# A change to a kernel

A Trainium2 kernel in raw Bass. Each change is traced through the code before it is run; then its result is given, and at the end why.

## The inputs

From the reference program:

~~~python
D_MODEL = 1024
BATCH = 1
SEQ = 256
DEPTH = 1
HEAD_DIM = 64
NSA_HEADS = 8
NSA_GROUPS = 2
NSA_REP = NSA_HEADS // NSA_GROUPS
CMP_BLOCK = 32
CMP_STRIDE = 16
CMP_HIDDEN = 256
SEL_BLOCK = 64
SEL_TOPK = 16
NSA_WINDOW = 512
NSA_QBLOCK = 128
SWA_HEADS = 8
SWA_KV_HEADS = 2
SWA_REP = SWA_HEADS // SWA_KV_HEADS
SWA_WINDOW = 128
SWA_QBLOCK = 128
D_FF = 4 * D_MODEL
NUM_BUCKETS = 32
MAX_DISTANCE = 1024
N_BIAS_HEADS = NSA_HEADS + SWA_HEADS
RMS_EPS = 1e-6
NSA_Q_DIM = NSA_HEADS * HEAD_DIM
NSA_KV_DIM = NSA_GROUPS * HEAD_DIM
SWA_Q_DIM = SWA_HEADS * HEAD_DIM
SWA_KV_DIM = SWA_KV_HEADS * HEAD_DIM
IN_SIZES = (NSA_Q_DIM,) + (NSA_KV_DIM,) * 6 + (3 * NSA_HEADS, SWA_Q_DIM, SWA_KV_DIM, SWA_KV_DIM, D_MODEL, D_MODEL)
IN_DIM = int(sum(IN_SIZES))
IN_OFFSETS = tuple(int(o) for o in np.cumsum(IN_SIZES)[:-1])
EPS = 1e-6
POOL_WINDOWS = (2, 4, 8, 16)
POOL_GROUPS = 4
POOL_WIDTH = D_MODEL // 2
POOL_GROUP_DIM = POOL_WIDTH // POOL_GROUPS
DN_HEADS = 8
CONV_WIDTH = 4
def setup_inputs(seed=0):
    out = dict(first_inputs(seed))
    for name, value in second_inputs(seed + 1).items():
        if name != "x":
            out[name + "_2"] = value
    return out
def setup_inputs(seed=0):
    import zlib
    import numpy as np
    out = dict(_drawn_inputs(seed))
    spreads = {}
    factors = {'attn_sinks': 6.288, 'dn_norm_w_2': 4.043, 'ffn_norm_w_2': 2.957}
    for name, (base, spread) in spreads.items():
        noise = np.random.default_rng([zlib.crc32(name.encode()), seed]).standard_normal(out[name].shape)
        drawn = base * np.exp(spread * noise) if base else spread * noise
        out[name] = jnp.asarray(drawn.astype(out[name].dtype))
    for name, factor in factors.items():
        out[name] = (out[name] * factor).astype(out[name].dtype)
    return out
~~~

## The kernel

This version passes the check below. Parts that the changes do not touch are left out, as marked.

~~~python
import math
import numpy as np
import concourse.bass as bass
from concourse import mybir
from concourse.alu_op_type import AluOpType as ALU
F32 = mybir.dt.float32
F32R = mybir.dt.float32r
U32 = mybir.dt.uint32
ACT = mybir.ActivationFunctionType
AX = mybir.AxisListType.X
P = 128
SEQ = 256
TT = SEQ // P
D = 1024
KC = D // P
# ... lines 16 to 18 left out
N_CMP = (SEQ - CMP_BLOCK) // CMP_STRIDE + 1
D_FF = 4 * D
EPS = 1e-6
# ... lines 22 to 24 left out
CONV_TAPS = 4
# ... lines 26 to 32 left out
RING = 3
# ... lines 34 to 37 left out
CONST = {}
# ... lines 39 to 44 left out
N_CONST = _c
FIRST_CONST = P + 33
_c = 0
PARAM = {}
# ... lines 49 to 56 left out
SPLIT_SLABS = ((0, "q_nsa", "features"), (1, "k_att", "features"), (2, "v_att", "rows"), (3, "q_swa", "features"),
# ... lines 58 to 60 left out
    + tuple((31 + s, f"qkv{s}", "features") for s in range(6))
OUT_HALF = 18
MLP_HALF = OUT_HALF + 4
# ... lines 64 to 70 stand in the diff
def t5_bucket_bounds():
    first = list(range(16))
    for b in range(16, 32):
        first.append(math.ceil(16 * 64 ** ((b - 16) / 16) - 1e-6))
    return first
def shape_constants():
    out = np.zeros((P, N_CONST), np.float32)
    def put(name, a):
        lo, n = CONST[name]
        out[:, lo:lo + n] = np.asarray(a, np.float32).reshape(-1, n)
# ... lines 81 to 110 left out
def build(nc, x, consts, params, gains, weights, keys_in, experts, out):
# ... lines 112 to 117 left out
    cst = sb("constants", [P, N_CONST])
    par = sb("parameters", [P, N_PARAM])
    ring = sb("weight_ring", [P, RING, SLAB])
    h_tok = sb("residual", [P, TT, D])
    uT = sb("normed_T", [P, KC, SEQ])
    gain_bc = sb("gain_rows", [P, 2, D])
    stat = sb("norm_stats", [P, 3, 8, 16])
    WORK = 30240
    work = sb("work", [P, WORK])
# ... lines 127 to 129 left out
    def C(name):
        lo, n = CONST[name]
        return cst[:, lo:lo + n]
    def PR(name):
        lo, n = PARAM[name]
        return par[:, lo:lo + n]
    def view(tensor, lo, *dims):
        n = int(np.prod(dims))
        names = [f"d{i}" for i in range(len(dims))]
        v = tensor[:, lo:lo + n]
        if len(dims) == 1:
            return v
        return v.rearrange(f"p ({' '.join(names)}) -> p {' '.join(names)}",
                           **{a: s for a, s in zip(names[1:], dims[1:])})
# ... lines 144 to 152 left out
    u_hi = split_part("mlp_in_hi", "normed_T", 0, [P, KC, SEQ])
    u_lo = split_part("mlp_in_lo", "work", 16384, [P, KC, SEQ])
# ... lines 155 to 158 left out
    q_nsa = view(work, 9216, 4, SEQ)
    q_swa = view(work, 10240, 4, SEQ)
    k_att = view(work, 11264, 3, SEQ)
# ... lines 162 to 166 left out
    o_nsa_T = view(work, 16384, 4, SEQ)
    o_swa_T = view(work, 10240, 4, SEQ)
    gate_a = view(work, 18432, KC, SEQ)
# ... lines 170 to 176 stand in the diff
    cmp_rep = view(work, 28928, 2, HEADS, 16)
    cmp_k = view(work, 29184, 16)
    cmp_scores = view(work, 29200, TT, HEADS, 16)
    cmp_pT = view(work, 29456, TT, P)
    cmp_v = view(work, 29712, 8, 64)
    sq_junk = work[:, 28672:28672 + 1024]
    pre = view(work, 0, 24, 260)
    X = view(work, 0, UNITS, P)
# ... lines 185 to 211 left out
    wT_q = [view(work, lo, HEADS, 4, CHUNK) for lo in (16480, 2048)]
    dn_T = z_T
    dn_up_at = (8288, 26208, None, 20576)
# ... lines 215 to 221 stand in the diff
    key_scores = view(work, 6144, 8, 2, N_KEYS)
    keys = view(work, 14432, 16, N_KEYS)
    dot_junk = view(work, 16480, D)
# ... lines 225 to 227 left out
    slots = [view(work, lo, 2 * D) for lo in (20480, 22528, 24576, 26624, 4096, 10240, 8192)] \
        + [cst[:, mixer_constants:mixer_constants + 2 * D], view(work, 12288, 2 * D)] \
        + [ring[:, r, half * 2 * D:(half + 1) * 2 * D] for r in (0, 1, 2) for half in range(2)] \
        + [uT[:, :, :].rearrange("p k n -> p (k n)"), view(work, 2048, 2 * D), view(work, 14432, 2 * D)]
# ... lines 232 to 288 left out
    def S(name):
        if name not in sems:
            sems[name] = nc.alloc_semaphore(name)
        return sems[name]
    bank_full = [nc.alloc_semaphore(f"bank{b}_full") for b in range(8)]
    bank_free = [nc.alloc_semaphore(f"bank{b}_free") for b in range(8)]
    slab_in = [nc.alloc_semaphore(f"slab{r}_loaded") for r in range(RING)]
    slot_in = [nc.alloc_semaphore(f"expert_slot{s}_loaded") for s in range(len(slots))]
# ... lines 297 to 299 left out
    def full(eng, name, bank=0):
        b, n = filled[name, bank]
        eng.wait_ge(bank_full[b], n)
        return psum[:, b, :]
    def freeing(eng):
        def free(ins, name, bank=0):
            b, n = filled[name, bank]
            ins.then_inc(bank_free[b], 1)
            eng.wait_ge(bank_free[b], n)
        return free
    signalled = {}
    def landed(eng, name):
        signalled[name] = signalled.get(name, 0) + 1
        eng.wait_ge(S(name), signalled[name])
# ... lines 314 to 321 stand in the diff
        return 2 * (n // 4) + n % 2, n % 4 // 2
    ATT = ((0, 1), (1, 1), (2, 1), (0, 0), (1, 0), (2, 0))
    def groups(n):
# ... lines 325 to 328 left out
    places = [n % RING for n in range(DN_UP)] + [None, None, 0, 1, 2, 2, 2, 2]
# ... lines 330 to 347 left out
    def half_views(h):
        n, name, cut = SPLIT_SLABS[h // 2]
        kcs = 4 if name == "mlp_out" else KC
        hi = w_hi[HI_PLACES[h]][:, :].rearrange("p (k n) -> p k n", k=KC if cut == "features" else kcs // 2)
        loaded, low = (t[:, n % RING, :].rearrange("p (k n) -> p k n", k=kcs) for t in (ring, w_lo))
        if cut == "features":
            part = slice((h % 2) * 256, (h % 2) * 256 + 256)
            return loaded[:, :, part], low[:, :, part], hi
        part = slice((h % 2) * kcs // 2, (h % 2 + 1) * kcs // 2)
        return loaded[:, part, :], low[:, part, :], hi
# ... lines 358 to 366 left out
    with block as block:
        @block.tensor
        def _(pe):
# ... lines 370 to 372 left out
            def open_bank(name, i=0):
                while next_bank[0] in held_banks:
                    next_bank[0] = (next_bank[0] + 1) % 8
                b = next_bank[0]
                next_bank[0] = (b + 1) % 8
                if fills[b]:
                    pe.wait_ge(bank_free[b], fills[b])
                fills[b] += 1
                filled[name, i] = (b, fills[b])
                return psum[:, b, :]
            def close_bank(ins, name, i=0):
                ins.then_inc(bank_full[filled[name, i][0]], 1)
            def take_slab():
                n = slab_n[0]
                slab_n[0] += 1
                pe.wait_ge(slab_in[places[n]], 16 * slab_loads(n))
                return ring[:, places[n], :]
            def slab_read(name, i=0):
                slab_last.append(filled[name, i])
            def mm(o, l, r, start=True, stop=True):
                return nc.tensor.matmul(o, l, r, start=start, stop=stop)
            ident = C("ident")
            def transposes(name, src, n_banks=4, norm=None, scale=None):
                banks = [open_bank(name, i) for i in range(n_banks)]
                for t in range(TT):
                    if norm is not None:
                        pe.wait_ge(S("normed_ready"), TT * norm + t + 1)
                    for i in range(n_banks):
                        for a in range(2):
                            c = 2 * i + a
                            o, rows = banks[i][:, a * SEQ + t * P:a * SEQ + (t + 1) * P], src[:, t, c * P:(c + 1) * P]
                            ins = nc.tensor.transpose(o, rows, ident) if scale is None else mm(o, rows, scale[:, t, :])
                        if t == TT - 1:
                            close_bank(ins, name, i)
            def feature_major(name, moving, kcs, groups=4, after=None, between=None):
                w = take_slab().rearrange("p (k n) -> p k n", k=kcs)
                n_banks = (groups + 1) // 2
                for i in range(n_banks):
                    ps = open_bank(name, i)
                    for a in range(min(2, groups - 2 * i)):
                        f = (2 * i + a) * P
                        for k in range(kcs):
                            if after and i == a == 0 and k % 2 == 0:
                                drained(pe, after, k // 2)
                            ins = mm(ps[:, a * SEQ:(a + 1) * SEQ], w[:, k, f:f + P], moving[:, k, :], k == 0, k == kcs - 1)
                    close_bank(ins, name, i)
                    if between:
# ... lines 420 to 435 stand in the diff
                mm(o, l_hi, r_hi, start, False)
                mm(o, l_hi, r_lo, False, False)
                return mm(o, l_lo, r_hi, False, stop)
            def split_features(name, groups=4, after=None, src=(u_hi, u_lo), between={}):
                for i in range(2):
                    if 2 * i in between:
                        between[2 * i]()
                    hi, lo = take_half()
                    ps = open_bank(name, i)
                    for a in range(min(2, groups - 2 * i)):
                        if a and 2 * i + a in between:
                            between[2 * i + a]()
                        f = slice(a * P, (a + 1) * P)
                        for k in range(KC):
                            if after and i == a == 0 and k % 2 == 0:
                                drained(pe, after, k // 2)
                            ins = three(ps[:, a * SEQ:(a + 1) * SEQ], hi[:, k, f], lo[:, k, f], src[0][:, k, :], src[1][:, k, :],
# ... lines 453 to 458 stand in the diff
                    hi, lo = take_half()
                    if mixed:
                        pe.wait_ge(S("mixed_ready"), 2 * part + 2)
                    for t in range(TT):
                        tok = slice(t * P, (t + 1) * P)
                        for k in range(KC // 2):
                            c = part * KC // 2 + k
                            ins = three(banks[t][:, 0:width], src_hi[:, c, tok], src_lo[:, c, tok], hi[:, k, 0:width], lo[:, k, 0:width],
                                        c == 0, c == KC - 1)
                        if part:
# ... lines 469 to 476 stand in the diff
            for table in range(2):
# ... lines 478 to 484 stand in the diff
                width = (t + 1) * P
                per = 512 // width
                q = q_nsa if br < 2 else q_swa
                for b in range(att_banks(t)):
                    ps = open_bank(f"scores{n}", b)
                    for a in range(per):
                        h = b * per + a
                        g, j = h // 4, h % 4
                        ins = mm(ps[:, a * width:(a + 1) * width], q[g * HD:(g + 1) * HD, j, t * P:(t + 1) * P],
                                 k_att[g * HD:(g + 1) * HD, br, 0:width])
# ... lines 495 to 517 left out
            for i in range(2):
                drained(pe, "q_nsa", i)
                drained(pe, "k_att", i)
# ... lines 521 to 627 left out
            for j in range(16):
                hi, lo = take_half()
# ... lines 630 to 809 left out
            def dn_up(j, t, parts=range(2)):
                pe.wait_ge(S(f"dn_up{j}_loaded"), 16)
# ... lines 812 to 835 left out
            def expert_in_T(t):
                pe.wait_ge(S("normed_ready"), TT * 3 + t + 1)
# ... lines 838 to 940 left out
        def _(dve):
            free = freeing(dve)
            chained = [0]
            V = nc.vector
            def settle(ins):
# ... lines 946 to 966 stand in the diff
                landed(dve, "normed_ready")
            def branch_gain(name, bank, t, half, gain):
                cols = slice(half * 512, (half + 1) * 512)
                ps = full(dve, name, bank)
                dve.wait_ge(S("norm_squares"), (6 if name == "mlp_out" else 0) + bank + 1)
                settle(V.tensor_tensor(branch_out[:, t, cols], ps, gain[:, cols], ALU.mult))
            def add_branch(n, name, banks, t):
                rstd_done(dve, n, t)
                for half in range(2):
                    cols = slice(half * 512, (half + 1) * 512)
                    free(V.scalar_tensor_tensor(out=h_tok[:, t, cols], in0=branch_out[:, t, cols], scalar=stat[:, 2, n, t:t + 1],
                                                in1=h_tok[:, t, cols], op0=ALU.mult, op1=ALU.add), name, banks[half])
            def drain_T_low(name, gain):
                g = PR(gain)
                for i in range(4):
                    ps = full(dve, name, i)
                    dve.wait_ge(S("u_hi_ready"), i + 1)
                    for a in range(2):
                        c = 2 * i + a
                        last = V.scalar_tensor_tensor(out=u_lo[:, c, :], in0=ps[:, a * SEQ:(a + 1) * SEQ], scalar=g[:, c:c + 1],
                                                      in1=u_hi[:, c, :].bitcast(F32), op0=ALU.mult, op1=ALU.subtract)
# ... lines 988 to 1017 stand in the diff
                per = 512 // width
                s = scores[:, 0:HEADS * width].rearrange("p (h k) -> p h k", k=width)
                table = 0 if br < 2 else 1
                if t and br != 1:
                    dve.wait_ge(S(f"toeplitz{table}_loaded"), 16)
                if n:
                    full(dve, f"probs_T{n - 1}", att_banks(ATT[n - 1][1]) - 1)
                for b in range(att_banks(t)):
                    ps = full(dve, f"scores{n}", b)
                    free(V.tensor_tensor(s[:, b * per:(b + 1) * per, :], ps.rearrange("p (h k) -> p h k", k=width),
                                         toeplitz[:, table, b * per:(b + 1) * per, 0:width][:, :, ::-1], ALU.add), f"scores{n}", b)
# ... lines 1029 to 1043 left out
            def att_combine(n):
# ... lines 1045 to 1047 left out
                dst = o_swa[:, t, :] if br == 2 else (o_nsa[:, t, :] if br == 0 else o_tmp)
# ... lines 1049 to 1053 left out
            def drain_cmp_in():
                for kv in range(2):
                    ps = full(dve, "cmp_kv", kv).rearrange("p (g m c l) -> p g m c l", g=2, c=8, l=2)
                    for lp in range(2):
                        rows = slice(lp * HD, (lp + 1) * HD)
                        for a in range(2):
                            for g in range(2):
                                dst = cmp_in[rows, kv, a * 8:(a + 1) * 8, g * 16:g * 16 + N_CMP]
                                last = V.tensor_copy(dst, ps[rows, g, a:a + N_CMP, :, lp].transpose([0, 2, 1]))
                    free(last, "cmp_kv", kv)
                    V.tensor_copy(cmp_in[:, kv, :, 15], PR("pos_k" if kv == 0 else "pos_v")).then_inc(S("cmp_in_ready"), 1)
# ... lines 1065 to 1075 left out
            for kv in range(2):
                drained(dve, "cmp_hid", kv)
                dve.wait_ge(S("cmp_act_zero"), 1)
                for jh in range(2):
                    hv = cmp_hid[:, kv, jh, :].rearrange("p (g n) -> p g n", g=2)
                    av = cmp_act[:, kv, jh, :].rearrange("p (g n) -> p g n", g=2)
                    last = V.tensor_scalar(av[:, :, 0:N_CMP], hv[:, :, 0:N_CMP], cmp_hid[:, kv, jh, 15:16], None, ALU.add)
                last.then_inc(S("cmp_pre_ready"), 1)
# ... lines 1084 to 1087 left out
            for jh in range(2):
                for g in range(2):
                    last = V.tensor_copy(cmp_rep[:, jh, g * 4:(g + 1) * 4, :],
                                         bc(cmp_act[:, 1, jh, g * 16:(g + 1) * 16], [P, 4, 16], 1))
            last.then_inc(S("cmp_rep_ready"), 1)
# ... lines 1093 to 1108 left out
            V.tensor_tensor(sv, sv, bc(cmp_max, [P, TT, HEADS, 16], 3), ALU.subtract).then_inc(S("cmp_shifted_ready"), 1)
# ... lines 1110 to 1118 left out
            for t in range(TT):
# ... lines 1120 to 1123 left out
                V.tensor_tensor(o_nsa[:, t, :], o_nsa[:, t, :], o_tmp, ALU.add).then_inc(S("o_nsa_ready"), 1)
# ... lines 1125 to 1133 left out
            for i in range(4):
# ... lines 1135 to 1140 left out
                V.tensor_tensor(mixed_lo[:, c, :], mixed_T[:, c, :], mixed_hi[:, c, :].bitcast(F32), ALU.subtract).then_inc(S("mixed_ready"), 1)
# ... lines 1142 to 1151 left out
            for s in range(8):
                for i in range(2):
# ... lines 1154 to 1156 left out
                    settle(V.tensor_tensor(hid, hid, hid, ALU.mult))
                    settle(V.tensor_copy(hidden_hi[:, f:f + 2, :], hid))
                    V.tensor_tensor(hidden_lo[:, f:f + 2, :], hid, hidden_hi[:, f:f + 2, :].bitcast(F32), ALU.subtract)\
# ... lines 1160 to 1162 left out
                branch_gain("mlp_out", half, 0, half, gain_bc[:, 1, :])
            add_branch(3, "mlp_out", (0, 1), 0)
            for half in range(2):
# ... lines 1166 to 1172 stand in the diff
            for i in range(4):
                ps = full(dve, "mix2_T", i)
                dve.wait_ge(S("u_hi_ready"), 4 + i + 1)
                c = slice(2 * i, 2 * i + 2)
                settle(V.tensor_tensor(uT[:, c, :], ps.rearrange("p (a n) -> p a n", a=2), bc(g_mix2[:, c], [P, 2, SEQ], 2), ALU.mult))
                free(V.tensor_tensor(u2_lo[:, c, :], uT[:, c, :], u2_hi[:, c, :].bitcast(F32), ALU.subtract), "mix2_T", i)
            cw = PR("conv_w").rearrange("p (c j) -> p c j", j=CONV_TAPS)
            def conv(s):
                for i in range(2):
# ... lines 1182 to 1184 left out
                    for a in range(2):
                        last = V.tensor_scalar(post[:, c + a, :], ps[:, a * SEQ:(a + 1) * SEQ], cw[:, c + a, CONV_TAPS - 1:CONV_TAPS], None, ALU.mult)
                    free(last, f"qkv{s}", i)
                    drained(dve, f"qkv{s}", i)
                for j in range(CONV_TAPS - 1):
                    for a in range(4):
                        c = 4 * s + a
                        last = V.scalar_tensor_tensor(out=post[:, c, :], in0=pre[:, c, j:j + SEQ], scalar=cw[:, c, j:j + 1],
# ... lines 1193 to 1195 left out
                last.then_inc(S("conv_ready"), 1)
# ... lines 1197 to 1237 left out
            V.tensor_tensor(win_b[:, :, 16:272], win_b[:, :, 16:272], xa[:, :, 16:272], ALU.subtract).then_inc(S("pooled_ready"), 1)
# ... lines 1239 to 1244 left out
            V.tensor_tensor(k_dec, g_last, g_cum, ALU.subtract).then_inc(S("k_dec_log_ready"), 1)
# ... lines 1246 to 1261 left out
            for G in range(4):
# ... lines 1263 to 1266 left out
                for a in range(4):
                    last = V.scalar_tensor_tensor(out=Dm[:, 4 * G + a, :], in0=ps[:, a, :], scalar=beta_r2[:, t, h0 + a:h0 + a + 1],
# ... lines 1269 to 1306 left out
            for c in range(N_CHUNKS):
                t, r = c // 2, (c % 2) * CHUNK
                rows = slice(r, r + CHUNK)
                for hg in range(2):
                    u = slice(t * HEADS + hg * 4, t * HEADS + hg * 4 + 4)
                    if c > 0:
                        ps = full(dve, f"o{c}", hg).rearrange("p (a n) -> p a n", a=4)
                        V.tensor_tensor(v_tok[rows, u, :], v_tok[rows, u, :], ps[rows, :, :], ALU.subtract).then_inc(S("new_values_ready"), 1)
                        landed(dve, "new_values_ready")
                if c < N_CHUNKS - 1:
                    for hg in range(2):
                        hs = slice(hg * 4, hg * 4 + 4)
                        ps = full(dve, f"kv{c}", hg).rearrange("p (a n) -> p a n", a=4)
                        if c == 0:
                            last = V.tensor_copy(state[:, hs, :], ps)
# ... lines 1322 to 1345 left out
            V.tensor_scalar(stat[:, 1, 5, :], stat[:, 0, 5, :], 1.0 / P, EPS, ALU.mult, ALU.add).then_inc(S("variance_ready"), 1)
# ... lines 1347 to 1356 left out
            for t in range(TT):
                u = slice(t * HEADS, (t + 1) * HEADS)
                V.tensor_tensor(o_tok[:, u, :], o_tok[:, u, :], bc(stat[:, 2, 5, u], [P, HEADS, P], 2), ALU.mult).then_inc(S("o_normed_ready"), 1)
# ... lines 1360 to 1362 left out
            def gate_outputs(t):
                for i in range(2):
                    ps = full(dve, "dn_T", 2 * t + i).rearrange("p (a c n) -> p a c n", a=4, c=2)
                    z = z_T[:, 4 * i:4 * i + 4, t * P:(t + 1) * P].rearrange("p a (c n) -> p a c n", c=2)
                    for c in range(2):
                        last = V.scalar_tensor_tensor(out=z[:, :, c, :], in0=ps[:, :, 1 - c, :], scalar=PR("dn_norm"), in1=z[:, :, c, :],
# ... lines 1369 to 1376 left out
            def add_dn(j, t):
# ... lines 1378 to 1381 left out
                V.tensor_tensor(mixed2_T[:, f, tok], mixed2_T[:, f, tok], gate_b2[:, f, tok], ALU.add).then_inc(S("mixed2_ready"), 1)
# ... lines 1383 to 1385 left out
            def add_mixer(t, half):
                ps = full(dve, "mix_out", half * TT + t)
                cols = slice(half * 512, (half + 1) * 512)
# ... lines 1389 to 1391 left out
                if half:
                    ins.then_inc(S("normed_ready"), 1)
# ... lines 1394 to 1403 left out
            def route(n, stage):
# ... lines 1405 to 1428 left out
                elif stage == 6:
# ... lines 1430 to 1432 left out
                    for h in range(2):
                        last = V.tensor_tensor(hot[:, h, :, :], bc(pos_f[:, h, :], [P, 16, 16], 2), bc(C("iota"), [P, 16, 16], 1), ALU.is_equal)
                    chain(last)
                else:
                    for h in range(2):
                        last = V.tensor_tensor(hot[:, h, :, :], hot[:, h, :, :], bc(top_f[:, h, :], [P, 16, 16], 1), ALU.mult)
                    chain(last)
                    chain(V.reduce_sum(picked, hot, AX))
                    V.scalar_tensor_tensor(out=expert[:, par, :], in0=picked[:, 0, :], scalar=float(N_KEYS), in1=picked[:, 1, :],
                                           op0=ALU.mult, op1=ALU.add).then_inc(S("routed"), 1)
                    landed(dve, "routed")
            def dot(n, i):
# ... lines 1445 to 1448 left out
                V.tensor_tensor_reduce(out=dot_junk, in0=xn[:, t, :], in1=slots[expert_slot[m]][:, 0:D], scale=1.0, scalar=0.0,
                                       op0=ALU.mult, op1=ALU.add, accum_out=dots[:, n % UNIT_BUFS, i:i + 1]).then_inc(S("dots_done"), 1)
# ... lines 1451 to 1460 left out
            def add_experts(t, half):
# ... lines 1462 to 1465 left out
                cols = slice(half * 512, (half + 1) * 512)
# ... lines 1467 to 1469 left out
            def finish(t):
                rstd_done(dve, 7, t)
                for half in range(2):
                    cols = slice(half * 512, (half + 1) * 512)
                    V.scalar_tensor_tensor(out=result[:, t, cols], in0=h_tok[:, t, cols], scalar=stat[:, 2, 7, t:t + 1],
                                           in1=gain_bc[:, 1, cols], op0=ALU.mult, op1=ALU.mult).then_inc(S("result_ready"), 1)
# ... lines 1476 to 1512 left out
        def _(act):
            free = freeing(act)
            A = nc.scalar
            def copy(out_, in_, scale=1.0):
# ... lines 1517 to 1529 stand in the diff
                g = PR(gain)
                for i in range(4):
                    ps = full(act, name, i)
                    for a in range(2):
# ... lines 1534 to 1548 stand in the diff
                drained(act, "bias", table)
            act.dma_start(bias_dram.rearrange("a h m -> h a m"), bias_rows[0:HEADS, :, :]).then_inc(S("bias_rows_stored"), 16)
            act.wait_ge(S("bias_rows_stored"), 16)
            for table in range(2):
# ... lines 1553 to 1564 stand in the diff
                landed(act, "nsa_gate_ready")
                free(copy(v_att[:, t, :], ps[:, 0:384]), "v_att", t)
            weight_high(7)
            weight_high(8)
            def att_exp(n):
# ... lines 1570 to 1572 left out
                if br == 2:
                    A.activation(sink_exp, sink_gap, ACT.Exp)
                for h in range(HEADS):
                    s = scores[:, h * width:(h + 1) * width]
                    last = A.activation(s, s, ACT.Exp, bias=neg_max[:, h:h + 1], accum_out=denom[:, h:h + 1])
                last.then_inc(S("probs_ready"), 1)
# ... lines 1579 to 1583 left out
            def drain_gate(name, dst, s, banks=range(2), func=ACT.Sigmoid):
# ... lines 1585 to 1619 left out
            for kv in range(2):
                act.wait_ge(S("cmp_pre_ready"), kv + 1)
                a = cmp_act[:, kv, :, :].rearrange("p a b -> p (a b)")
                A.activation(a, a, ACT.Gelu_apprx_tanh).then_inc(S("cmp_act_ready"), 1)
# ... lines 1624 to 1632 left out
            A.activation(a, a, ACT.Exp).then_inc(S("cmp_exp_ready"), 1)
# ... lines 1634 to 1647 left out
            def squares(n, part, src):
                A.activation(sq_junk[:, 0:src.shape[1]], src, ACT.Square, scale=D ** -0.5,
                             accum_out=stat[:, 0, n, part:part + 1]).then_inc(S("norm_squares"), 1)
# ... lines 1651 to 1660 left out
            weight_high(24)
            drain_T_high("mlp_T", "g_mlp")
            for j in range(16):
                ps = full(act, f"mlp_in{j // 2}", j % 2)
                free(A.activation(hidden[:, 2 * j:2 * j + 2, :].rearrange("p a n -> p (a n)"), ps, ACT.Relu), f"mlp_in{j // 2}", j % 2)
                weight_high(MLP_HALF + 3 + j)
            for h in range(HIDDEN_HALF + 3, QKV_HALF + 1):
                weight_high(h)
            for t in range(TT):
# ... lines 1670 to 1676 stand in the diff
            def drain_qkv(s):
                for i in range(2):
                    ps = full(act, f"qkv{s}", i)
                    c = 4 * s + 2 * i
                    copy(pre[:, c:c + 2, 3:3 + SEQ], ps.rearrange("p (a n) -> p a n", a=2)).then_inc(S("qkv_copied"), 1)
                    if s < 4 or (s, i) == (4, 0):
                        weight_high(QKV_HALF + 3 + 2 * s + i)
            def silu(s):
                act.wait_ge(S("conv_ready"), s + 1)
                a = post[:, 4 * s:4 * s + 4, :].rearrange("p a n -> p (a n)")
                A.activation(a, a, ACT.Silu).then_inc(S("silu_ready"), 1)
                landed(act, "silu_ready")
                if s < 4:
                    if s >= 2:
                        full(act, f"ssq{s - 2}")
                    A.activation(square_buf[:, s % 2, :, :].rearrange("p a n -> p (a n)"), a, ACT.Square).then_inc(S("squares_ready"), 1)
# ... lines 1693 to 1700 left out
            A.activation(a_exp, a_abs, ACT.Exp).then_inc(S("a_exp_done"), 1)
# ... lines 1702 to 1704 left out
            A.activation(a_ln, a_exp, ACT.Ln, bias=1.0).then_inc(S("softplus_ready"), 1)
# ... lines 1706 to 1723 left out
            A.activation(k_dec, k_dec, ACT.Exp).then_inc(S("e_factors_ready"), 1)
# ... lines 1725 to 1727 left out
            for G in range(4):
                ps = full(act, "decay_rows", G)
                A.activation(eR[:, 4 * G:4 * G + 4, :].rearrange("p a n -> p (a n)"), ps, ACT.Exp).then_inc(S("decay_rows_copied"), 1)
                landed(act, "decay_rows_copied")
            for G in range(4):
# ... lines 1733 to 1736 left out
                A.activation(a, a, ACT.Exp).then_inc(S("decay_ready"), 1)
# ... lines 1738 to 1759 left out
            for c in range(N_CHUNKS):
# ... lines 1761 to 1767 left out
                for hg in range(2):
                    u = slice(t * HEADS + hg * 4, t * HEADS + hg * 4 + 4)
                    dst = X if c else o_tok
# ... lines 1771 to 1773 left out
            def mixer_squares(t, half):
                drained(act, "mix_out", half * TT + t)
                A.activation(work[:, 29280:29792], h_tok[:, t, half * 512:(half + 1) * 512], ACT.Square, scale=D ** -0.5,
                             accum_out=stat[:, 0, 6, 2 * t + half:2 * t + half + 1]).then_inc(S("norm_squares"), 1)
# ... lines 1778 to 1798 left out
            def gate_exp(n):
# ... lines 1800 to 1802 left out
                A.activation(gate_e[:, par, :], gate_e[:, par, :], ACT.Exp, scale=token_scale(n),
                             accum_out=gate_s[:, par, 0:1]).then_inc(S("gate_exp_ready"), 1)
                landed(act, "gate_exp_ready")
            def gelu(n, k):
                par, (lo, hi) = n % UNIT_BUFS, groups(n)[k]
                act.wait_ge(S("dots_done"), n * TOPK + hi)
                A.activation(acts[:, par, lo:hi], dots[:, par, lo:hi], ACT.Gelu, scale=token_scale(n)).then_inc(S("gelu_ready"), 1)
            def diagonals(n, k):
                par = n % UNIT_BUFS
                act.wait_ge(S("coef_ready"), group_number(n, k) + 1)
                for i in range(*groups(n)[k]):
# ... lines 1814 to 1816 left out
                    A.activation(diags[:, m % DIAGS, :], C("ident"), ACT.Copy, scale=coef[:, par, i:i + 1]).then_inc(S("diag_ready"), 1)
# ... lines 1818 to 1824 left out
            def closing_squares(t):
                for half in range(2):
                    act.wait_ge(S("experts_added"), 2 * t + half + 1)
                    A.activation(work[:, 29280:29792], h_tok[:, t, half * 512:(half + 1) * 512], ACT.Square, scale=D ** -0.5,
                                 accum_out=stat[:, 0, 7, 2 * t + half:2 * t + half + 1]).then_inc(S("norm_squares"), 1)
# ... lines 1830 to 1863 left out
        def _(pool):
            free = freeing(pool)
            G_ = nc.gpsimd
# ... lines 1867 to 1873 stand in the diff
                        mean = stat[:, 1, n, 2 + t:3 + t]
                        G_.tensor_tensor(mean, sums[:, 2 * t:2 * t + 1], sums[:, 2 * t + 1:2 * t + 2], ALU.add).then_inc(S("mean_parts"), 1)
                        landed(pool, "mean_parts")
                    G_.tensor_tensor(stat[:, 1, n, cols], mean, C("eps"), ALU.add).then_inc(S("mean_parts"), 1)
                    landed(pool, "mean_parts")
                else:
                    variances[0] += 1
                    pool.wait_ge(S("variance_ready"), variances[0])
                G_.tensor_tensor(stat[:, 2, n, cols], stat[:, 1, n, cols], C("neg_half")[:, 0:cols.stop - cols.start], ALU.pow)\
                    .then_inc(S("rstd_ready"), 1)
                landed(pool, "rstd_ready")
# ... lines 1885 to 1895 stand in the diff
            pool.wait_ge(S("mixed_ready"), 4)
            for h in range(OUT_HALF + 2, MLP_HALF + 2):
                weight_low(h)
            for n in (1, 2):
                for t in range(TT):
                    rstd(n, t)
            for h in range(MLP_HALF + 2, QKV_HALF + 1):
                weight_low(h)
# ... lines 1904 to 1910 stand in the diff
                drained(pool, f"ssq{2 * kind}")
                G_.tensor_tensor(kq_norms[:, kind, :, :].rearrange("p t h -> p (t h)"), kq_squares[:, kind, :, :].rearrange("p t h -> p (t h)"),
                                 C("neg_half"), ALU.pow).then_inc(S("kq_norms_ready"), 1)
# ... lines 1914 to 1936 left out
            for c in range(1, N_CHUNKS - 1):
                t, r = c // 2, CHUNK - (c % 2) * CHUNK
                o_rows = slice(r, r + CHUNK)
                for hg in range(2):
# ... lines 1941 to 1943 left out
                    G_.tensor_tensor(o_tok[o_rows, u, :], o_tok[o_rows, u, :], X[o_rows, u, :], ALU.add).then_inc(S("o_added"), 1)
# ... lines 1945 to 1970 left out
            for m in range(UNITS * TOPK):
                if m == EARLY_SLOTS:
                    rstd(6, 1)
                gather(m)
            for t in range(TT):
# ... lines 1976 to 1982 stand in the diff
            for n in range(N_SLABS):
                if places[n] is None:
                    continue
                if n == MIX + 1:
                    full(sp, f"Y{LEVELS - 1}", 3)
                    dn_up_quarter(1)
                    dn_up_quarter(2)
                    sp.wait_ge(S("q_gated_ready"), 4)
                    dn_up_quarter(0)
                if n == MIX + 2:
                    drained(sp, f"kv{N_CHUNKS - 2}", 1)
                    dn_up_quarter(3)
                    full(sp, f"inner{N_CHUNKS - 1}", 1)
                    sp.dma_start(keys, keys_in.rearrange("p (a n) -> p a n", n=N_KEYS)).then_inc(S("keys_loaded"), 16)
                if n >= RING:
                    b, v = slab_last[slab_before(n)]
                    if b == "mlp":
                        sp.wait_ge(S("mlp_out_half_read"), v)
                    else:
                        sp.wait_ge(bank_full[b], v)
                if n == 0:
                    for half, sem in enumerate((S("first_half_loaded"), slab_in[0])):
                        cols = slice(half * 256, half * 256 + 256)
                        sp.dma_start(ring[:, 0, :].rearrange("p (k n) -> p k n", k=KC)[:, :, cols],
# ... lines 2007 to 2012 stand in the diff
                    drained(sp, "mlp_out", 3)
                    sp.dma_start(gain_bc[:, :, :], gains[2:4].unsqueeze(0).to_broadcast([P, 2, D])).then_inc(S("gains_loaded"), 16)
            for t in range(TT):
                for half in range(2):
                    cols = slice(half * 512, (half + 1) * 512)
                    sp.wait_ge(S("result_ready"), 2 * t + half + 1)
                    sp.dma_start(out[t * P:(t + 1) * P, cols], result[:, t, cols]).then_inc(S("result_stored"), 16)
            sp.wait_ge(S("result_stored"), 32 * TT)
def lay_out(a):
# ... lines 2022 to 2045 left out
    cols = [k0, k0 + 512, q0, q0 + 512, v0, v0 + 512, 0, gb0, gb0 + 512, z0, z0 + 512, ga0, ga0 + 512]
# ... lines 2047 to 2055 left out
    def put(name, v):
        lo, n = PARAM[name]
# ... lines 2058 to 2094 left out
~~~

## The check

Each version is built for the chip and then run in the instruction-level simulator with its race detector on. The run must end, and the outputs must be finite and agree with the reference within bounds. A version can fail by a data race, a semaphore race, a deadlock, NaN or inf, wrong values, a read of memory that it has not written, or a refusal by the build. The simulator fills memory that was never written with NaN and refuses most reads of bytes that still belong to an earlier tile.

## Change 1, to the kernel above

~~~diff
--- before.py
+++ after.py
@@ -64,7 +64,7 @@
 HIDDEN_HALF = MLP_HALF + 16
 QKV_HALF = HIDDEN_HALF + 16
 SPLIT_HALVES = 2 * len(SPLIT_SLABS)
-DVE_HALVES = (5, QKV_HALF + 1)
+DVE_HALVES = (0, 5, QKV_HALF + 1)
 HI_PLACES = [(22528, 24576, 26624)[h % 3] for h in range(OUT_HALF)] + [0, 2048, 4096, 8192] \
     + [(18432, 20480, 22528)[h % 3] for h in range(QKV_HALF - MLP_HALF)] \
     + [(26624, 22528, 24576)[h % 3] for h in range(SPLIT_HALVES - QKV_HALF)]
@@ -170,7 +170,6 @@
     gate_b = view(work, 20480, KC, SEQ)
     mixed_T = view(work, 22528, KC, SEQ)
     branch_out = view(work, 24576, TT, D)
-    normed = view(work, 26624, TT, D)
     cmp_rows = view(work, 6144, 2, 256)
     cmp_hid = view(work, 28672, 2, 2, 32)
     cmp_act = view(work, 28800, 2, 2, 32)
@@ -215,7 +214,7 @@
     u2_hi = split_part("mixer_in_hi", "work", 18528, [P, KC, SEQ])
     u2_lo = split_part("mixer_in_lo", "work", 16480, [P, KC, SEQ])
     mixed2_T = view(work, 12384, KC, SEQ)
-    mlp_scale = view(work, 26624, TT, P)
+    mix_scale = mlp_scale = view(work, 26624, TT, P)
     mixer_scale = view(work, 12384, TT, P)
     xn = view(work, 0, TT, D)
     q_peer = view(work, 2048, 2, 4, SEQ)
@@ -314,8 +313,8 @@
     def drained(eng, name, bank=0):
         b, n = filled[name, bank]
         eng.wait_ge(bank_free[b], n)
-    RSTDS = [(0, None), (1, 0), (1, 1), (2, 0), (2, 1), (3, 0), (3, 1), (4, 0), (4, 1), (5, None), (6, 0), (6, 1), (7, 0), (7, 1)]
-    SQUARES = {(1, 0): 3, (1, 1): 4, (2, 0): 5, (2, 1): 6, (3, 0): 8, (3, 1): 10, (4, 0): 11, (4, 1): 12, (6, 0): 14, (6, 1): 16, (7, 0): 18, (7, 1): 20}
+    RSTDS = [(0, 0), (0, 1), (1, 0), (1, 1), (2, 0), (2, 1), (3, 0), (3, 1), (4, 0), (4, 1), (5, None), (6, 0), (6, 1), (7, 0), (7, 1)]
+    SQUARES = {(0, 0): 1, (0, 1): 2, (1, 0): 3, (1, 1): 4, (2, 0): 5, (2, 1): 6, (3, 0): 8, (3, 1): 10, (4, 0): 11, (4, 1): 12, (6, 0): 14, (6, 1): 16, (7, 0): 18, (7, 1): 20}
     def rstd_done(eng, n, t=None):
         eng.wait_ge(S("rstd_ready"), RSTDS.index((n, t)) + 1)
     def unit(n):
@@ -420,16 +419,21 @@
                         between(i)
                 slab_read(name, n_banks - 1)
             split_n = [0]
-            def take_half():
+            def next_half():
                 h = split_n[0]
                 split_n[0] += 1
                 if h % 2 == 0:
                     assert slab_n[0] == SPLIT_SLABS[h // 2][0]
                     slab_n[0] += 1
+                return h
+            def low_ready(h):
                 if h in DVE_HALVES:
                     pe.wait_ge(S("vector_weight_lo_ready"), DVE_HALVES.index(h) + 1)
                 else:
                     pe.wait_ge(S("weight_lo_ready"), h + 1 - sum(g < h for g in DVE_HALVES))
+            def take_half():
+                h = next_half()
+                low_ready(h)
                 _, lo, hi = half_views(h)
                 return hi, lo
             def three(o, l_hi, l_lo, r_hi, r_lo, start, stop):
@@ -453,6 +457,31 @@
                                         k == 0, k == KC - 1)
                     close_bank(ins, name, i)
                 slab_read(name, 1)
+            def first_features(name, after):
+                for i in range(2):
+                    h = next_half()
+                    _, lo, hi = half_views(h)
+                    ps = open_bank(name, i)
+                    if h == 0:
+                        pe.wait_ge(S("vector_weight_hi_ready"), 1)
+                    else:
+                        pe.wait_ge(S("weight_hi_ready"), h)
+                    for a in range(2):
+                        f, o = slice(a * P, (a + 1) * P), ps[:, a * SEQ:(a + 1) * SEQ]
+                        for k in range(KC):
+                            if i == a == 0 and k % 2 == 0:
+                                pe.wait_ge(S("mix_hi_ready"), k // 2 + 1)
+                            mm(o, hi[:, k, f], u_hi[:, k, :], k == 0, False)
+                        if a == 0:
+                            low_ready(h)
+                        for k in range(KC):
+                            mm(o, lo[:, k, f], u_hi[:, k, :], False, False)
+                        for k in range(KC):
+                            if i == a == 0 and k % 2 == 0:
+                                drained(pe, after, k // 2)
+                            ins = mm(o, hi[:, k, f], u_lo[:, k, :], False, k == KC - 1)
+                    close_bank(ins, name, i)
+                slab_read(name, 1)
             def split_rows(name, src_hi, src_lo, width, bank=0, mixed=False):
                 banks = [open_bank(name, bank + t) for t in range(TT)]
                 for part in range(2):
@@ -469,8 +498,9 @@
                             close_bank(ins, name, bank + t)
                 slab_read(name, bank + 1)
             pe.wait_ge(S("constants_loaded"), 16)
-            transposes("mix_T", normed, norm=0)
-            split_features("q_nsa", after="mix_T")
+            transposes("mix_T", h_tok, norm=0, scale=mix_scale)
+            first_features("q_nsa", "mix_T")
+            split_features("k_att", groups=3)
             pe.wait_ge(S("more_constants_loaded"), 16)
             pe.wait_ge(S("parameters_loaded"), 16)
             buckets = C("buckets").rearrange("p (a m) -> p a m", a=2)
@@ -478,7 +508,6 @@
                 ps = open_bank("bias", table)
                 close_bank(mm(ps[0:HEADS, 0:BIAS_ROW], PR("rel_bias")[0:33, table * HEADS:(table + 1) * HEADS], buckets[0:33, table, :]),
                            "bias", table)
-            split_features("k_att", groups=3)
             split_rows("v_att", u_hi, u_lo, 408)
             def att_scores(n):
                 br, t = ATT[n]
@@ -946,21 +975,6 @@
                 chained[0] += 1
                 ins.then_inc(S("vector_chain"), 1)
                 dve.wait_ge(S("vector_chain"), chained[0])
-            def mean_squares(n, src, tiles, scratch):
-                for t in tiles:
-                    settle(V.tensor_tensor_reduce(out=scratch, in0=src[:, t, :], in1=src[:, t, :], scale=1.0, scalar=0.0,
-                                                  op0=ALU.mult, op1=ALU.add, accum_out=stat[:, 0, n, t:t + 1]))
-                cols = slice(tiles[0], tiles[-1] + 1)
-                V.tensor_scalar(stat[:, 1, n, cols], stat[:, 0, n, cols], 1.0 / D, EPS, ALU.mult, ALU.add).then_inc(S("variance_ready"), 1)
-                landed(dve, "variance_ready")
-            def scaled(n, t, src, dst, gain=None, sem="normed_ready"):
-                r = stat[:, 2, n, t:t + 1]
-                if gain is None:
-                    ins = V.tensor_scalar(dst[:, t, :], src[:, t, :], r, None, ALU.mult)
-                else:
-                    ins = V.scalar_tensor_tensor(out=dst[:, t, :], in0=src[:, t, :], scalar=r, in1=gain, op0=ALU.mult, op1=ALU.mult)
-                ins.then_inc(S(sem), 1)
-                landed(dve, sem)
             def scale_diagonal(n, t, dst):
                 rstd_done(dve, n, t)
                 V.tensor_scalar(dst[:, t, :], C("ident"), stat[:, 2, n, t:t + 1], None, ALU.mult).then_inc(S("normed_ready"), 1)
@@ -988,30 +1002,29 @@
                     free(last, name, i)
             V.memset(cmp_act.rearrange("p a b c -> p (a b c)"), 0.0).then_inc(S("cmp_act_zero"), 1)
             landed(dve, "cmp_act_zero")
-            dve.wait_ge(S("x_loaded"), 16)
-            mean_squares(0, h_tok, range(TT), work[:, 4096:4096 + D])
-            rstd_done(dve, 0)
+            def vector_weight_low(h):
+                if h:
+                    dve.wait_ge(S("weight_hi_ready"), h)
+                loaded, low, high = half_views(h)
+                V.tensor_tensor(low, loaded, high.bitcast(F32), ALU.subtract).then_inc(S("vector_weight_lo_ready"), 1)
+                landed(dve, "vector_weight_lo_ready")
             for t in range(TT):
-                scaled(0, t, h_tok, normed)
-            dve.wait_ge(S("parameters_loaded"), 16)
+                scale_diagonal(0, t, mix_scale)
+            dve.wait_ge(S("first_half_loaded"), 16)
+            loaded, low, high = half_views(0)
+            V.tensor_copy(high, loaded).then_inc(S("vector_weight_hi_ready"), 1)
+            landed(dve, "vector_weight_hi_ready")
+            vector_weight_low(DVE_HALVES[0])
             g_mix = PR("g_mix")
             for i in range(4):
                 ps = full(dve, "mix_T", i)
-                for a in range(2):
-                    c = 2 * i + a
-                    last = V.tensor_scalar(u_hi[:, c, :], ps[:, a * SEQ:(a + 1) * SEQ], g_mix[:, c:c + 1], None, ALU.mult)
-                settle(last)
+                dve.wait_ge(S("mix_hi_ready"), i + 1)
                 for a in range(2):
                     c = 2 * i + a
                     last = V.scalar_tensor_tensor(out=u_lo[:, c, :], in0=ps[:, a * SEQ:(a + 1) * SEQ], scalar=g_mix[:, c:c + 1],
                                                   in1=u_hi[:, c, :].bitcast(F32), op0=ALU.mult, op1=ALU.subtract)
                 free(last, "mix_T", i)
-            def vector_weight_low(h):
-                dve.wait_ge(S("weight_hi_ready"), h + 1)
-                loaded, low, high = half_views(h)
-                V.tensor_tensor(low, loaded, high.bitcast(F32), ALU.subtract).then_inc(S("vector_weight_lo_ready"), 1)
-                landed(dve, "vector_weight_lo_ready")
-            vector_weight_low(DVE_HALVES[0])
+            vector_weight_low(DVE_HALVES[1])
             def att_softmax(n):
                 br, t = ATT[n]
                 width = (t + 1) * P
@@ -1166,7 +1179,7 @@
                 branch_gain("mlp_out", 2 + half, 1, half, gain_bc[:, 1, :])
             scale_diagonal(4, 0, mixer_scale)
             add_branch(3, "mlp_out", (2, 3), 1)
-            vector_weight_low(DVE_HALVES[1])
+            vector_weight_low(DVE_HALVES[2])
             scale_diagonal(4, 1, mixer_scale)
             settle(V.memset(pre[:, :, 0:3], 0.0))
             g_mix2 = PR("g_mix2")
@@ -1517,13 +1530,12 @@
                 return A.activation(out_, in_, ACT.Copy, scale=scale)
             act.dma_start(cst[:, 0:FIRST_CONST], consts[:, 0:FIRST_CONST]).then_inc(S("constants_loaded"), 16)
             act.dma_start(par[:, :], params).then_inc(S("parameters_loaded"), 16)
-            act.dma_start(cst[:, FIRST_CONST:], consts[:, FIRST_CONST:]).then_inc(S("more_constants_loaded"), 16)
             def weight_high(h):
                 n = SPLIT_SLABS[h // 2][0]
                 before = [g for g in range(h) if HI_PLACES[g] == HI_PLACES[h]]
                 if before:
                     half_read(act, before[-1])
-                act.wait_ge(S("first_half_loaded") if h == 0 else slab_in[n % RING], 16 * (n // RING + 1))
+                act.wait_ge(slab_in[n % RING], 16 * (n // RING + 1))
                 loaded, _, high = half_views(h)
                 copy(high, loaded).then_inc(S("weight_hi_ready"), 1)
             def drain_T_high(name, gain, dst=u_hi):
@@ -1534,15 +1546,31 @@
                         c = 2 * i + a
                         last = copy(dst[:, c, :], ps[:, a * SEQ:(a + 1) * SEQ], g[:, c:c + 1])
                     last.then_inc(S("u_hi_ready"), 1)
-            weight_high(0)
+            for t in range(TT):
+                act.wait_ge(S(f"x{t}_loaded"), 16)
+                A.activation(work[:, 4096:4096 + D], h_tok[:, t, :], ACT.Square, scale=D ** -0.5, accum_out=stat[:, 0, 0, t:t + 1]).then_inc(S("input_squares"), 1)
+                landed(act, "input_squares")
+            act.wait_ge(S("parameters_loaded"), 16)
+            g_mix = PR("g_mix")
+            for i in range(4):
+                ps = full(act, "mix_T", i)
+                for a in range(2):
+                    c = 2 * i + a
+                    last = copy(u_hi[:, c, :], ps[:, a * SEQ:(a + 1) * SEQ], g_mix[:, c:c + 1])
+                last.then_inc(S("mix_hi_ready"), 1)
             weight_high(1)
-            full(act, "mix_T", 3)
             weight_high(2)
             scale = float(HD) ** -0.5
             for i in range(2):
                 ps = full(act, "q_nsa", i)
                 free(copy(q_nsa[:, 2 * i:2 * i + 2, :].rearrange("p a n -> p (a n)"), ps, scale), "q_nsa", i)
                 weight_high(3 + i)
+            ps = full(act, "k_att", 0)
+            free(copy(k_att[:, 0:2, :].rearrange("p a n -> p (a n)"), ps), "k_att", 0)
+            weight_high(5)
+            ps = full(act, "k_att", 1)
+            free(copy(k_att[:, 2, :], ps[:, 0:SEQ]), "k_att", 1)
+            weight_high(6)
             for table in range(2):
                 ps = full(act, "bias", table)
                 free(copy(bias_rows[0:HEADS, table, :], ps[0:HEADS, 0:BIAS_ROW]), "bias", table)
@@ -1553,12 +1581,6 @@
                 act.dma_start(toeplitz[:, table, :, :],
                               bass.AP(bias_dram, table * HEADS * BIAS_ROW, [[1, P], [BIAS_ROW, HEADS], [1, SEQ]]))\
                     .then_inc(S(f"toeplitz{table}_loaded"), 16)
-            ps = full(act, "k_att", 0)
-            free(copy(k_att[:, 0:2, :].rearrange("p a n -> p (a n)"), ps), "k_att", 0)
-            weight_high(5)
-            ps = full(act, "k_att", 1)
-            free(copy(k_att[:, 2, :], ps[:, 0:SEQ]), "k_att", 1)
-            weight_high(6)
             for t in range(TT):
                 ps = full(act, "v_att", t)
                 A.activation(nsa_gate[:, t, :, :].rearrange("p h b -> p (h b)"), ps[:, 384:408], ACT.Sigmoid).then_inc(S("nsa_gate_ready"), 1)
@@ -1670,7 +1692,7 @@
                 for half in range(2):
                     squares(3, 2 * t + half, full(act, "mlp_out", 2 * t + half))
             residual_squares(4, "mlp_out", ((0, 1), (2, 3)), (0, ))
-            weight_high(DVE_HALVES[1])
+            weight_high(DVE_HALVES[2])
             residual_squares(4, "mlp_out", ((0, 1), (2, 3)), (1, ))
             weight_high(QKV_HALF + 2)
             drain_T_high("mix2_T", "g_mix2", u2_hi)
@@ -1867,7 +1889,7 @@
             def rstd(n, t=None, width=TT):
                 cols = slice(0, width) if t is None else slice(t, t + 1)
                 if (n, t) in SQUARES:
-                    pool.wait_ge(S("norm_squares"), SQUARES[n, t])
+                    pool.wait_ge(S("norm_squares" if n else "input_squares"), SQUARES[n, t])
                     sums = stat[:, 0, n, :]
                     mean = sums[:, cols]
                     if n in (1, 3, 6, 7):
@@ -1885,11 +1907,12 @@
             variances = [0]
             pool.wait_ge(S("constants_loaded"), 16)
             def weight_low(h):
-                pool.wait_ge(S("weight_hi_ready"), h + 1)
+                pool.wait_ge(S("weight_hi_ready"), h)
                 loaded, low, high = half_views(h)
                 G_.tensor_tensor(low, loaded, high.bitcast(F32), ALU.subtract).then_inc(S("weight_lo_ready"), 1)
                 landed(pool, "weight_lo_ready")
-            rstd(0)
+            for t in range(TT):
+                rstd(0, t)
             for h in range(OUT_HALF + 2):
                 if h not in DVE_HALVES:
                     weight_low(h)
@@ -1904,7 +1927,7 @@
             for n, t in ((3, 0), (3, 1), (4, 0), (4, 1)):
                 rstd(n, t)
             drained(pool, "mix2_T", 3)
-            for h in range(DVE_HALVES[1] + 1, SPLIT_HALVES):
+            for h in range(DVE_HALVES[2] + 1, SPLIT_HALVES):
                 weight_low(h)
             for kind in range(2):
                 drained(pool, f"ssq{2 * kind + 1}")
@@ -1976,7 +1999,8 @@
                 rstd(7, t)
         @block.sync
         def _(sp):
-            sp.dma_start(h_tok[:, :, :], x.rearrange("(t p) d -> p t d", p=P)).then_inc(S("x_loaded"), 16)
+            for t in range(TT):
+                sp.dma_start(h_tok[:, t, :], x[t * P:(t + 1) * P, :]).then_inc(S(f"x{t}_loaded"), 16)
             def dn_up_quarter(j):
                 cols = slice(j % 2 * 256, j % 2 * 256 + 256)
                 sp.dma_start(dn_up_w[j], weights[DN_UP + j // 2].rearrange("p (k n) -> p k n", k=KC)[:, :, cols]).then_inc(S(f"dn_up{j}_loaded"), 16)
@@ -2007,6 +2031,8 @@
                                      weights[0].rearrange("p (k n) -> p k n", k=KC)[:, :, cols]).then_inc(sem, 16)
                 else:
                     sp.dma_start(ring[:, places[n], :], weights[n]).then_inc(slab_in[places[n]], 16)
+                if n == 1:
+                    sp.dma_start(cst[:, FIRST_CONST:], consts[:, FIRST_CONST:]).then_inc(S("more_constants_loaded"), 16)
                 if n == 3:
                     sp.dma_start(gain_bc[:, :, :], gains[0:2].unsqueeze(0).to_broadcast([P, 2, D])).then_inc(S("gains_loaded"), 16)
                 if n == 40:
~~~

### Trace

1. Hunks in order.
- `DVE_HALVES` gains 0, so indices [0], [1], [2] become halves 0, 5, QKV_HALF+1.
- `normed` is removed; `mix_scale` aliases `mlp_scale` at work 26624..26880.
- `RSTDS` splits (0, None) into (0,0) and (0,1), and `SQUARES` gains (0,0) and (0,1).
- PE: `take_half` is split; `first_features` is new; mix_T becomes a matmul with a diagonal; k_att moves before bias.
- DVE: `mean_squares` and `scaled` go; DVE makes the high and low of half 0; u_hi moves to ACT.
- ACT: input squares into work 4096..5120, u_hi drains, no `weight_high(0)`, k_att drained before bias.
- Pool: `input_squares`, two `rstd(0, t)`, `weight_low` waits for h.
- SP: x in two DMAs, later constants after slab 1.

2. Start-up chain. SP raises x0_loaded and x1_loaded. ACT waits 16 on each, squares `h_tok[:, t, :]` with scale D^-0.5 into `stat[:, 0, 0, t]`, and raises `input_squares` to 1 and 2, landing each before the shared junk is rewritten. Pool waits 1 then 2. For n = 0 the branch `if n in (1, 3, 6, 7)` is skipped, so mean is one column, eps is added, then pow. rstd_ready reaches 1 and 2; `RSTDS.index((0, 0)) + 1` = 1 and (0,1) gives 2. Every later index rises by one along with one more pool increment. Scale D^-0.5 squared is 1/D, so the mean of squares is right.

3. Are `C("eps")` and `C("neg_half")` loaded that early? Pool waits only `constants_loaded`, which covers columns 0..160: ident's 128 plus 33. The table of CONST is left out. `neg_half` was already read by the old `rstd(0)`; an odd 33 suits a power-of-two block or blocks plus one eps column, but the layout is not printed. No printed line shows eps outside, and it stays a small residue.

4. Variance count. The old `mean_squares` raised `variance_ready` once, and `rstd(0)` took `variances[0]` = 1. Both are gone, so `rstd(5)` waits 1 and the DVE line for stat 5 raises the first. This agrees. `norm_squares` thresholds stay, since n = 0 uses its own semaphore.

5. mix_T. DVE `scale_diagonal(0, t, mix_scale)` raises normed_ready to 1, 2; PE waits `TT * norm + t + 1` = 1, 2. The ident read is ordered through Pool's constants wait and rstd_ready. The matmul gives h_tok^T times diag(rstd), in fp32, the form already offered by `scale=`. Each of the four writes in a bank starts afresh on disjoint columns; by the Trainium skill's PSUM page a first matmul clears bits, not data, so nothing is lost.

6. Does half 2's high part, at 26624..28672, overwrite mix_scale early? `weight_high(2)` follows ACT's loop, whose i = 3 trip does `full(act, "mix_T", 3)`. Banks close only at t = 1, after both diagonals are read by all earlier matmuls, which complete in order. Closed. Half 0 lies at 22528 and half 1 at 24576, clear of it.

7. PSUM sharing of mix_T by two engines. ACT reads bank i twice and the second copy raises mix_hi_ready. DVE does `dve.wait_ge(S("mix_hi_ready"), i + 1)` before its own reads of that bank, then frees it. ACT may be on i+1 while DVE is on i: different banks. ACT is FIFO by the skill's PSUM page, so the second copy covers the first. No collision.

8. Parameters. DVE lost its `parameters_loaded` wait. Its g_mix read comes after mix_hi_ready, which ACT raises only after `act.wait_ge(S("parameters_loaded"), 16)`. Ordered. The ACT copy with a [P,1] scale matches `drain_T_high`, and the DVE subtract matches `drain_T_low`.

9. Half 0 on DVE. It waits `first_half_loaded` 16, whose DMA fills columns 0..256, exactly half 0's columns. The tensor_copy writes the high tensor, raises vector_weight_hi_ready and lands; then `vector_weight_low(0)` skips its ACT wait and raises vector_weight_lo_ready to 1. Half 1 by ACT waits slab_in[0] at 16, the DMA of columns 256..512. Correct.

10. Counts for the other halves. `weight_high(1)` is now increment 1, so half h is increment h: calls run 1, 2, 3, 4, 5, 6, 7, 8. Pool waits h; DVE for 5 waits 5. weight_lo_ready: half 1 needs 1+1-1 = 1 (Pool's first), half 4 needs 4, half 6 needs 7-2 = 5 (after 1, 2, 3, 4, 6). vector_weight_lo_ready for 5 needs 2. QKV_HALF+1 needs 3, and the tail loop starts at `DVE_HALVES[2] + 1`. All agree.

11. `first_features` by hand. i = 0, h = 0: PE waits the high, then for k = 0, 2, 4, 6 mix_hi_ready 1..4, eight hi·hi products with start at k = 0; low_ready(0) gives lo·hi; then `drained(pe, after, k // 2)` before hi·lo with stop at k = 7. a = 1 starts after a = 0 has finished, so the bank-wide clearing of bits cuts off no open group. i = 1, h = 1 waits weight_hi_ready 1, then weight_lo_ready 1. The three products match `three`, only reordered. The u_hi and u_lo waits in the first trip cover the rest.

12. Is there a cycle? PE's mix_T needs only DVE diagonals; DVE's half-0 work needs SP only; ACT's drain needs mix_T; PE's last pass needs DVE's u_lo, which needs ACT. `weight_high(1)` follows ACT's drains and waits on nothing from PE's q_nsa. `weight_high(3)` waits the half 0 read (its `half_read` body is left out; q_nsa bank 0 was already full at ACT's drain). No cycle.

13. Swap of k_att and bias. Banks: mix_T 0-3, q_nsa 4-5, k_att 6-7, bias 0-1, v_att 2-3. Bias waits bank_free 1, supplied by DVE's mix_T frees. PE and ACT both take k_att first. k_att needs halves 2 and 3: 2 is before the q_nsa drain, 3 inside it. `weight_high(6)` needs slab 3, loaded by SP once q_nsa's bank 5 is full; DVE and Pool reads of slab 0 precede those matmuls. The address of bias_rows is left out, so its overlap with k_att cannot be tested; halves 2 to 4 were already live beside it before.

14. Later constants. SP issues them after n = 1, with no wait before it, and PE still waits `more_constants_loaded` before buckets. Closed.

15. Scratch 4096..5120 on ACT against the low buffers, whose placement is left out. DVE writes low(0) only after rstd_ready 2, and Pool writes low(1) after its own rstd(0,1); both follow input_squares 2. Ordered at any address.

16. Names. Every printed use of `normed`, `mean_squares`, `scaled` and x_loaded disappears in the diff; `SQUARES` keys and DVE_HALVES indices are all updated.

17. Weighing. No fault found in the printed lines. The riskiest new access is the shared read of mix_T by ACT and DVE, closed by `dve.wait_ge(S("mix_hi_ready"), i + 1)`; next is mix_scale under half 2, closed by the i = 3 wait. The residue is the unprinted placement of eps and bias_rows. The forecast is a pass.

Verdict before the run: it passes the check (chance of passing: 88 in 100).

### Result

The version passed the check. It also gave the right result on a Trainium2 chip.

## Why change 1 passed

A near version failed with a data race:

~~~text
RaceCondition: Single-core race (core 0)
WRITE(work) without proper synchronization with prior op WRITE(work) which is DVE instruction #1, but this WRITE is only synchronized with DVE instructions through #0.
Prior Instruction I-5891 : DVE Memset out=[dt.float32@work_set+28800:[[30240, 128], [1, 128]]] mode=Const constant=0  update:S[cmp_act_zero]++1
Current Instruction I-8926 : ACT Activation wait:S[x0_loaded]>=16 out=[dt.float32@work_set+28672:[[30240, 128], [1, 1024]], dt.float32@norm_stats_set:[[384, 128], [1, 1]]] in=[dt.float32@residual_set:[[2048, 128], [1, 1024]], 0, 0.03125, 0] func=ActivationFunctionType.Square  update:S[input_squares]++1
~~~

From that version to this one:

~~~diff
--- before.py
+++ after.py
@@ -1549,5 +1549,5 @@
             for t in range(TT):
                 act.wait_ge(S(f"x{t}_loaded"), 16)
-                A.activation(sq_junk, h_tok[:, t, :], ACT.Square, scale=D ** -0.5, accum_out=stat[:, 0, 0, t:t + 1]).then_inc(S("input_squares"), 1)
+                A.activation(work[:, 4096:4096 + D], h_tok[:, t, :], ACT.Square, scale=D ** -0.5, accum_out=stat[:, 0, 0, t:t + 1]).then_inc(S("input_squares"), 1)
                 landed(act, "input_squares")
             act.wait_ge(S("parameters_loaded"), 16)
~~~

The easiest place to break was the scratch for the new ACT squares. At the start ACT waits only for `S(f"x{t}_loaded")`, so nothing orders it with DVE's opening `V.memset(cmp_act...)`, which raises `cmp_act_zero`.

`cmp_act` is `view(work, 28800, 2, 2, 32)`: 128 columns, 28800..28928. The near version squared into `sq_junk`, columns 28672..29696, which contains all of them. Its message names exactly this pair: the DVE Memset at 28800 is DVE instruction #1, and the ACT Activation at 28672 is ordered with DVE only through #0. Two unordered writes to the same bytes are a race; that rule comes from the message. Had the squares landed second, the zeros would likely be lost (not run).

The passing line writes `work[:, 4096:4096 + D]`, columns 4096..5120, clear of `cmp_act`. The deleted `mean_squares(0, ...)` call used the same columns on DVE itself, after its memset in that engine's order.

The two trips share the scratch safely through `landed(act, "input_squares")`. The shared read of `mix_T` holds through `dve.wait_ge(S("mix_hi_ready"), i + 1)`.

The trace in hindsight. The forecast was right. Steps 7, 10 and 11 carry the pass: the counts recompute, with halves 1, 4 and 6 needing 1, 4 and 5, and the bank order of ACT and DVE holds.

The trace is incomplete at the real risk. Step 15 tests the scratch at 4096 only against the low buffers, and no step asks whether ACT's early write meets the unordered memset at 28800..28928. Step 17 then ranks other accesses as riskiest.

Steps 3, 12 and 13 rested partly on left-out lines: the place of `eps`, the body of `half_read` and the address of `bias_rows`. The simulator pass settles that these gave no fault there; the chip run shows a right result.

To carry over. When a scratch-writing operation moves to another engine and runs early, compare the scratch's columns with every start-up write of the other engines, such as a memset, that no semaphore orders with it.
